# A change to a kernel

A Trainium2 kernel in raw Bass. Each change is traced through the code before it is run; then its result is given, and at the end why.

## The inputs

From the reference program:

~~~python
D_MODEL = 1024
BATCH = 1
SEQ = 1024
DEPTH = 2
CHUNK = 64
N_A = DEPTH // 2
N_B = DEPTH - N_A
HEAD_DIM = 64
H_A = D_MODEL // HEAD_DIM
D_ATT = H_A * HEAD_DIM
Q_BLOCK = 128
H_B = D_MODEL // HEAD_DIM
KV_B = 4
GROUP_B = H_B // KV_B
WINDOW = 128
N_WIN_CHUNKS = WINDOW // CHUNK
D_FF = 2816
CONV_W = 3
EPS = 1e-6
NEG = -1e30
kernel_name = "yoco_fox_swa_sink_convffn_adaln"
_drawn_inputs = setup_inputs
def setup_inputs(seed: int = 0) -> dict:
    key = jax.random.key(seed)
    ks = jax.random.split(key, 24)
    D = D_MODEL
    nrm = jax.random.normal
    f32 = jnp.float32
    return {
        "x": nrm(ks[0], (BATCH, SEQ, D), f32),
        "c": nrm(ks[1], (BATCH, D), f32),
        "ada_w": nrm(ks[2], (DEPTH, D, 6 * D), f32) * (0.5 * D ** -0.5),
        "ada_b": nrm(ks[3], (DEPTH, 6 * D), f32) * 0.02,
        "norm1_g": 1.0 + 0.02 * nrm(ks[4], (DEPTH, D), f32),
        "norm2_g": 1.0 + 0.02 * nrm(ks[5], (DEPTH, D), f32),
        "a_w_in": nrm(ks[6], (N_A, D, 3 * D_ATT + H_A), f32) * D ** -0.5,
        "a_b_f": 2.0 + 0.5 * nrm(ks[7], (N_A, H_A), f32),
        "a_w_o": nrm(ks[8], (N_A, D_ATT, D), f32) * D_ATT ** -0.5,
        "kv_ada_w": nrm(ks[9], (D, 2 * D), f32) * (0.5 * D ** -0.5),
        "kv_ada_b": nrm(ks[10], (2 * D,), f32) * 0.02,
        "kv_norm_g": 1.0 + 0.02 * nrm(ks[11], (D,), f32),
        "kv_w": nrm(ks[12], (D, 2 * KV_B * HEAD_DIM), f32) * D ** -0.5,
        "b_w_q": nrm(ks[13], (N_B, D, H_B * HEAD_DIM), f32) * D ** -0.5,
        "b_sinks": nrm(ks[14], (N_B, H_B), f32),
        "b_w_o": nrm(ks[15], (N_B, H_B * HEAD_DIM, D), f32) * (H_B * HEAD_DIM) ** -0.5,
        "ffn_w_up": nrm(ks[16], (DEPTH, D, 2 * D_FF), f32) * D ** -0.5,
        "ffn_conv_w": nrm(ks[17], (DEPTH, CONV_W, 2 * D_FF), f32) * CONV_W ** -0.5,
        "ffn_conv_b": nrm(ks[18], (DEPTH, 2 * D_FF), f32) * 0.02,
        "ffn_w_down": nrm(ks[19], (DEPTH, D_FF, D), f32) * D_FF ** -0.5,
        "final_g": 1.0 + 0.02 * nrm(ks[20], (D,), f32),
    }
def setup_inputs(seed=0):
    import zlib
    import numpy as np
    out = dict(_drawn_inputs(seed))
    spreads = {}
    factors = {'norm1_g': 8.0,
     'norm2_g': 6.618,
     'kv_ada_b': 8.0,
     'kv_norm_g': 8.0,
     'b_sinks': 4.38,
     'ffn_conv_b': 7.198,
     'final_g': 2.937}
    for name, (base, spread) in spreads.items():
        noise = np.random.default_rng([zlib.crc32(name.encode()), seed]).standard_normal(out[name].shape)
        drawn = base * np.exp(spread * noise) if base else spread * noise
        out[name] = __import__('jax').numpy.asarray(drawn.astype(out[name].dtype))
    for name, factor in factors.items():
        out[name] = (out[name] * factor).astype(out[name].dtype)
    return out
~~~

## The kernel

This version passes the check below. Parts that the changes do not touch are left out, as marked.

~~~python
from contextlib import ExitStack
import numpy as np
import concourse.bass as bass
from concourse import mybir
F32 = mybir.dt.float32
F32R = mybir.dt.float32r
ALU = mybir.AluOpType
ACT = mybir.ActivationFunctionType
P = 128
D = 1024
S = 1024
HALF = 512
KT = D // P
HD = 64
NH = D // HD
KV = 4
CH = 64
FF = 2816
FT = FF // P
NG = 4
EPS = 1e-6
NEG = -1e30
QSCALE = 1.0 / 8.0
W_ATT_A = 0
W_OUT_A = W_ATT_A + 6 * NG
W_FFN = [W_OUT_A + 8, 0]
W_KV = W_FFN[0] + 3 * FT
W_Q_B = W_KV + 4
W_OUT_B = W_Q_B + 8
W_FFN[1] = W_OUT_B + 8
W_TILES = W_FFN[1] + 3 * FT
RAW = 2
SPL = 3
M_SH1, M_SC1, M_G1, M_SH2, M_SC2, M_G2 = (8 * i for i in range(6))
M_L1 = 48
M_KV = 96
G_N1, G_N2, G_KV, G_FIN = 0, 16, 32, 40
TASKS = [(0, kb) for kb in range(4)] + [(1, kb) for kb in range(8)]
NT = len(TASKS)
LAG = 3
NP = 4
MAXIMA = [(i, 0) for i in range(8)] + [(i, 1) for i in range(4, 8)]
NM = len(MAXIMA)
MAX_V = [0, 0, 0, 3, 3, 3, 3, 0]
MAX_K = (1, 4, 7)
MAX_T = [[2, 1, 1, 1, 1, 1, 1, 2, 2, 0, 0, 0], [0, 0, 2, 1, 2, 1, 2, 1, 2, 1, 0, 0]]
MAX_T.append(MAX_T[0])
V_EARLY = 3
V_TASK = 4 * NT - V_EARLY
PREFACE = 16
FILL_1 = [2] * 16
FILL_1_FIRST = [2] * 8
FILL_2 = [0] * (2 * NT) + [1, 1, 1, 1, 1, 2] * 2 + [3, 2, 2, 2] * 2
PAIR_LOADS = {27: (0, 1, 2), 28: (3, 4), 30: (5,), 33: (6,)}
PAIR_SPLITS = {33: (0,), 34: (1,)}
PAIRS_BEHIND = list(range(2, 8))
OUT_BEHIND = list(range(7))
PAIRS = FT
NORMAL = 2
PRODUCTS = [("A11", "B11", 3), ("A12", "B21", 0), ("S1", "T1", 1), ("S2", "T2", 3), ("S4", "B22", 1),
            ("A22", "T4", 2), ("S3", "T3", 3)]
T_AT = {"T1": 0, "T3": 1, "T2": 2, "T4": 3}
BLOCKS = 4 * NORMAL + 9 * (PAIRS - NORMAL) + 4
ADA_PAIRS = list(range(3, 19))
def pair_block(p):
    return 4 * p if p < NORMAL else 4 * NORMAL + 9 * (p - NORMAL)
def pair_tile(p):
    return 2 * p if p < NORMAL else 2 * NORMAL + 3 * (p - NORMAL)
def last_block_of(t):
    if t < 2 * NORMAL:
        return [2, 3, 5, 7][t]
    if t >= 3 * FT - 2:
        return BLOCKS - 4 + 2 * (t - 3 * FT + 2) + 1
    return pair_block(NORMAL + (t - 2 * NORMAL) // 3) + [4, 5, 8][(t - 2 * NORMAL) % 3]
def half_block(it, half):
    p = 2 * it + 2 + half
    return pair_block(p) + 7 if p < PAIRS else BLOCKS - 4 + 2 * half
def up_count(layer, p, i):
    per_layer = 2 * NORMAL + 7 * (PAIRS - NORMAL)
    return per_layer * layer + (2 * p if p < NORMAL else 2 * NORMAL + 7 * (p - NORMAL)) + i + 1
def strassen_count(layer, p):
    return (PAIRS - NORMAL) * layer + p - NORMAL
def maxima_at(counts, at):
    a = sum(counts[:at])
    return range(a, a + counts[at])
def task_span(t):
    c, kb = TASKS[t]
    lo = max(kb * P, c * HALF)
    return lo, (c + 1) * HALF - lo
def qk_part(n):
    return (n % 2, n // 2) if n < 4 else (n % 4 // 2, n % 2)
def qk_pos(n):
    pair = n // 4
    if pair == 0:
        return 2 + n % 2
    return 6 * (pair // 2) + 4 * (pair % 2) + n % 4 // 2
def qk_steps(g, T):
    if T < 2 * NT:
        fill, done, first = (FILL_1, 0, 8 * g + 4) if g else (FILL_1_FIRST, PREFACE, 4)
    elif g < NG - 1:
        fill, done, first = FILL_2, 0, 8 * g + 8
    else:
        return []
    if T >= len(fill):
        return []
    a = done + sum(fill[:T])
    return [(first + i // KT, i % KT) for i in range(a, a + fill[T])]
def qk_done(g, T):
    return [n for n, k in (qk_steps(g, T - 1) if T else []) if k == KT - 1]
def program(nc, x_t, c_row, ada_t, mod_b, gains, w_stream, w_f, b_f, sinks, conv, ident, mask,
            stair, alibi, out_t):
    ctx = ExitStack()
    with ctx:
        base = (nc.sbuf_base + 63) // 64 * 64
        K_ = 1024
        def at(name, shape, dt, kb):
            return nc.alloc_sbuf_tensor_at(name, shape, dt, offset=base + int(kb * K_))
        def sem(name):
            return ctx.enter_context(nc.semaphore(name))
        H = at("H", [P, KT, 2, S], F32R, 0)
        Hf = at("Hf", [P, KT, 2, S], F32, 0)
        ada_raw0 = at("ada_raw0", [P, KT, 2, D], F32, 0)
        cb0 = at("cb0", [P, D], F32, 160)
        X = at("X", [P, KT, S], F32, 64)
        w_raw = at("w_raw", [P, RAW, 1024], F32, 96)
        w_spl = at("w_spl", [P, SPL, 2, 1024], F32R, 104)
        QS = [at(f"QS{i}", [P, 2, S], F32R, kb) for i, kb in enumerate((64, 80))]
        QM = [at(f"QM{i}", [P, 2, S], F32R, kb) for i, kb in enumerate((72, 88))]
        KS = [at(f"KS{i}", [P, 2, S], F32R, kb) for i, kb in enumerate((128, 144))]
        KL = [at(f"KL{i}", [P, 2, S], F32R, kb) for i, kb in enumerate((136, 152))]
        V = at("V", [P, KT, 2, 6, HD], F32R, 160)
        negF = at("negF", [P, 2, S], F32, 184)
        PH = [at(f"PH{i}", [P, HALF], F32R, 192 + 2 * i) for i in range(NP)]
        PF = [at(f"PF{i}", [P, HALF], F32, 200 + 2 * i) for i in range(NP)]
        PL = [at(f"PL{i}", [P, HALF], F32R, 200 + 2 * i) for i in range(NP)]
        O_st = at("O_st", [P, S], F32, 208)
        rec = at("rec", [P, HALF], F32, 212)
        ada_raw_o = at("ada_raw_o", [P, 2, 4, D], F32, 160)
        cbO = at("cbO", [P, D], F32, 204)
        O_rawA = at("O_rawA", [P, 4, S], F32, 128)
        wvg = at("wvg", [P, KT, 2, 272], F32R, 128)
        zb = at("zb", [P, 8, 16], F32, 205.5)
        za = at("za", [P, 8, 16], F32, 206)
        ze = at("ze", [P, 8, 16], F32, 206.5)
        zl = at("zl", [P, 8, 16], F32, 207)
        lf = at("lf", [P, 8, 16], F32, 207.5)
        wf_raw = at("wf_raw", [P, KT, 16], F32, 204)
        tri = at("tri", [P, P], F32, 204.5)
        mask_f = at("mask_f", [P, P], F32, 205)
        nF16 = at("nF16", [16, S], F32, 200)
        sq = at("sq", [P, 2, S], F32, 145)
        ss = at("ss", [P, S], F32, 156)
        rstd = at("rstd", [P, S], F32, 180)
        tn = at("tn", [P, 2, S], F32, 184)
        hf = at("hf", [P, 2, S], F32, 192)
        TB = at("TB", [P, 4, 2, 4, HALF], F32R, 128)
        TBf = at("TBf", [P, 4, 2, 4, HALF], F32, 128)
        tnF = at("tnF", [P, 2, S], F32, 192)
        rstdF = at("rstdF", [P, S], F32, 200)
        T13 = at("T13", [P, 2, HALF], F32, 204)
        T24 = at("T24", [P, 2, HALF], F32, 210)
        cV = at("cV", [P, 2, S], F32, 192)
        cG = at("cG", [P, S], F32, 200)
        sU = at("sU", [P, HALF], F32, 204)
        s5 = at("s5", [P, HALF], F32, 206)
        S3f = at("S3f", [P, HALF], F32, 208)
        ada_raw_f = at("ada_raw_f", [P, 2, HALF], F32, 210)
        cbF = at("cbF", [P, HALF], F32, 214)
        PAD = CH
        KSB = at("KSB", [P, KV, PAD + S], F32R, 128)
        KLB = at("KLB", [P, KV, PAD + S], F32R, 145)
        VB = at("VB", [P, 8, KV, 2, HD], F32R, 162)
        VBs = at("VBs", [P, 8, KV, 2, HD], F32R, 64)
        QB = at("QB", [P, 2, S // CH, 2, CH], F32R, 80)
        PB = [at(f"PB{i}", [P, 4, P], F32, kb) for i, kb in enumerate((178, 180, 196))]
        PTB = [at(f"PTB{i}", [P, 2, 512], F32R, kb) for i, kb in enumerate((182, 200))]
        bias_s = at("bias_s", [P, 8, P], F32, 186)
        O_stB = [at(f"O_stB{i}", [P, S], F32, kb) for i, kb in enumerate((190, 204))]
        O_tmpB = at("O_tmpB", [P, 4, CH], F32, 194)
        CB = 215.5
        mask_r = at("mask_r", [P, P], F32R, CB + 0.0)
        id_r = at("id_r", [P, P], F32R, CB + 0.5)
# ... lines 183 to 204 left out
        BK = [ctx.enter_context(nc.psum_tensor(f"bank{i}", [P, 4, HALF], F32)) for i in range(2)]
        def bank(i, lo=0, hi=HALF):
            return BK[i // 4][:, i % 4, lo:hi]
        def pair(i):
            return BK[i // 4][:, i % 4:i % 4 + 2, :].rearrange("p a b -> p (a b)")
        PV_BANK, PJ_BANK = 6, 7
        dO = nc.dram_tensor("scratch_o", [8, P, S], F32).ap()
        dX = nc.dram_tensor("scratch_x", [KT, P, S], F32).ap()
        dF = nc.dram_tensor("scratch_f", [16, S], F32).ap()
        dC = nc.dram_tensor("scratch_c", [1, D], F32).ap()
# ... lines 215 to 318 left out
        NORM_IN = [None, (wo_ev, 0), (dn_ev, 80), (wo_ev, 8), (dn_ev, 88 + 80)]
        MODS = [(G_N1, M_SC1, M_SH1), (G_N2, M_SC2, M_SH2), (G_KV, M_KV + 8, M_KV),
                (G_N1 + 8, M_L1 + M_SC1, M_L1 + M_SH1), (G_N2 + 8, M_L1 + M_SC2, M_L1 + M_SH2)]
        def tile_order(pos):
            return pos - 3 * FT * sum(pos >= w0 + 3 * FT for w0 in W_FFN)
        def block_at(layer, b, part, lo=0, hi=HALF):
            u = (W_FFN[layer] + b // 2) % SPL
            return w_spl[:, u, part, b % 2 * HALF + lo:b % 2 * HALF + hi]
        def raw_at(layer, tile, half):
            return w_raw[:, (W_FFN[layer] + tile) % RAW, half * HALF:half * HALF + HALF]
        def raw_value(layer, tile):
            return 16 * ((W_FFN[layer] + tile) // RAW + 1)
        def weight_source(layer, p, name):
            t = pair_tile(p)
            if name == "S3":
                return S3f[:]
            return raw_at(layer, t + (name in ("S1", "A22")), int(name in ("A12", "S4", "A22")))
        def hid_at(it, s, part):
            if it == FT // 2 - 1:
                return TB[:, 2, part, 2 * s:2 * s + 2, :]
            return H[:, 2 * s:2 * s + 2, part, HALF:S]
        def hf_at(k):
            return TBf[:, k % 4, 0, 2 * (k // 4):2 * (k // 4) + 2, :].rearrange("p a b -> p (a b)")
        def q_bank(hp, hh):
            return 6 + hh if hp else hh
# ... lines 344 to 346 left out
            def load(pos, u, free):
                if free is not None:
                    sp.wait_ge(w_ready, free)
                sp.dma_start(w_raw[:, u % RAW, :], w_stream[pos]).then_inc(raw_in[u % RAW], 16)
# ... lines 351 to 413 left out
            def tile(pos):
                for layer, w0 in enumerate(W_FFN):
                    if 0 <= pos - (w0 + 3 * FT) < SPL:
                        pool.wait_ge(b_used, BLOCKS * (layer + 1) - 6 + 2 * (pos - (w0 + 3 * FT)) + 2)
                        split(pos, pos, 16 * (pos // RAW + 1), None)
                        return
                split(pos, pos, 16 * (pos // RAW + 1), tile_order(pos) - SPL + 1)
            def ffn(layer):
                w0, n0 = W_FFN[layer], BLOCKS * layer
                def low(b, src):
                    pool.wait_ge(b_hi, n0 + b + 1)
                    for q in (0, 256):
                        last = pool.tensor_tensor(block_at(layer, b, 1, q, q + 256), src[:, q:q + 256],
                                                  block_at(layer, b, 0, q, q + 256).bitcast(F32), ALU.subtract)
                    last.then_inc(b_ready, 1)
                def blocks(dst, x, y, op):
                    for q in (0, 256):
                        last = pool.tensor_tensor(dst[:, q:q + 256], x[:, q:q + 256], y[:, q:q + 256], op)
                    last.then_inc(s_sum, 1)
                def raw(t):
                    pool.wait_ge(raw_in[(w0 + t) % RAW], raw_value(layer, t))
# ... lines 435 to 478 left out
        def _(pe):
# ... lines 480 to 488 left out
            def h_cols(lo, n):
                return lambda k, part: H[:, k, part, lo:lo + n]
            def w_tile(u):
                return lambda k, part: w_spl[:, u % SPL, part, k * P:k * P + P]
            def over_partitions(src, first, last_one, release=0, released=w_used):
                for hh in range(2):
                    last = pe.matmul(bank(hh), ones[:], src[:, hh * HALF:hh * HALF + HALF], start=first, stop=last_one)
                    if hh == 0 and release:
                        last.then_inc(released, release)
                last.then_inc(sum_ps, 1)
            def square_sum(n, release=0, released=w_used):
                pe.wait_ge(ss_done, 7 * n)
                over_partitions(ss, True, False, release, released)
                pe.wait_ge(sq_done, 8 * n + 8)
                over_partitions(sq[:, 1], False, True)
# ... lines 504 to 550 left out
            def v_step(g, tt, between=True):
# ... lines 552 to 555 left out
                else:
                    pe.wait_ge(v_lo, 8 * g + tt - 1)
                maxima = list(maxima_at(MAX_V, tt)) if between else []
                for k in range(KT):
                    last = product(bank(6 + tt % 2, 0, 256), lambda k, a: H[:, k, a, tt * P:tt * P + P],
# ... lines 561 to 593 left out
            def turn_max(h):
                pe.wait_ge(nm_done, 3 * h + 3)
                pe.transpose(bank(0, 0, P)[0:16], nmx[h % 2][:], id_f[:]).then_inc(mt_ps, 1)
# ... lines 597 to 651 left out
            for g in range(NG):
# ... lines 653 to 656 left out
                for T in range(4 * NT):
                    hl, t = T // NT, T % NT
                    score(g, T)
                    if T >= LAG:
                        value(g, T - LAG)
                    maxima = list(maxima_at(MAX_T[hl], t)) if hl < 3 else []
                    steps = qk_steps(g, T)
                    while maxima or steps:
# ... lines 665 to 674 left out
            def out_step(layer, m, k, release=0):
                for hh in range(2):
                    last = product(bank(4 + 2 * ((m + layer) % 2) + hh), w_tile([W_OUT_A, W_OUT_B][layer] + m),
                                   h_cols(hh * HALF, HALF), [k], release=release * (hh == 0))
                if k == KT - 1:
                    last.then_inc(wo_ps, 1)
            def out_tile(layer, m):
                pe.wait_ge(w_ready, tile_order([W_OUT_A, W_OUT_B][layer] + m) + 1)
                if m >= 2:
                    pe.wait_ge(wo_ev, 8 * layer + m - 1)
                for k in range(KT):
                    if m == 0:
                        pe.wait_ge(o_lo, 8 * layer + k + 1)
                    out_step(layer, m, k, int(k == 0 and m > 0))
            def out_first(ks):
                for k in ks:
                    if k == 0:
                        pe.wait_ge(w_ready, tile_order(W_OUT_B) + 1)
                        pe.wait_ge(qB_lo, 16)
                    pe.wait_ge(o_lo, 8 + k + 1)
                    out_step(1, 0, k, int(k == 0))
            def out_two():
                out_first(OUT_BEHIND)
                pe.wait_ge(w_ready, tile_order(W_OUT_B + 1) + 1)
                pe.wait_ge(o_addB, 64)
                for k in range(KT - 1):
                    out_step(1, 1, k)
                out_first([KT - 1])
                out_step(1, 1, KT - 1, 1)
            def ffn(layer):
                w0, n0 = W_FFN[layer], BLOCKS * layer
                used = [0]
                def first_of(mm):
                    if used[0]:
                        mm.then_inc(b_used, used[0])
                    used[0] = 0
# ... lines 711 to 753 left out
                        if name == "S4":
                            pe.wait_ge(u_copy, 4 * n + 2)
                        if name == "S3":
                            pe.wait_ge(u_copy, 4 * n + 3)
                        for k in range(4):
                            if right in T_AT:
                                mov = lambda y: TB[:, k, y, T_AT[right], :]
                            else:
                                k0, h0 = 4 * (right[1] == "2"), HALF * (right[2] == "2")
                                mov = lambda y: H[:, k0 + k, y, h0:h0 + HALF]
                            last = three(bank(b), pair_block(p) + i, k, mov, k == 0 and name in ("A11", "A12", "S1", "A22"),
                                         k == 3, k == 0)
                        last.then_inc(up_ps, 1)
                        used[0] = 1
                def down(it, half):
                    b = half_block(it, half)
                    pe.wait_ge(b_ready, n0 + b + 2)
                    for m in range(4 * half, 4 * half + 4):
                        if it == 0 and m == 0:
                            pe.wait_ge(cv2, 2 * FT * layer + 4)
                        elif it or m >= 2:
                            pe.wait_ge(dn_ev, 88 * layer + 8 * it + m - 1)
                        for hh in range(2):
                            for s in range(2):
                                if m + hh == 0:
                                    pe.wait_ge(hid_lo, FT * layer + 2 * it + s + 1)
                                last = three(bank(4 + 2 * (m % 2) + hh), b + s, m % 4,
                                             lambda y: hid_at(it, s, y)[:, hh, :], s == 0, s == 1, m % 4 + hh + s == 0)
                        last.then_inc(dn_ps, 1)
                    used[0] = 2
                first_pair()
                second_pair()
                for p in range(NORMAL, PAIRS):
                    it, half = (p - NORMAL) // 2, p % 2
                    seven(p)
                    down(it, half)
                down(FT // 2 - 1, 0)
                down(FT // 2 - 1, 1)
                return used[0]
            for m in range(8):
                out_tile(0, m)
            square_sum(1, 1)
            square_sum(2, ffn(0), b_used)
            pe.wait_ge(w_ready, tile_order(W_KV + 1) + 1)
            for k in range(KT):
                pe.wait_ge(h_lo, 16 + k + 1)
                for n in range(4):
                    last = product(bank(n), w_tile(W_KV + n // 2), h_cols((n % 2) * HALF, HALF), [k])
                    if k == KT - 1:
                        last.then_inc(kb_ps, 1)
            for k in range(KT):
                if k % 4 == 0:
                    pe.wait_ge(w_ready, tile_order(W_KV + 2 + k // 4) + 1)
                for tt in range(8):
                    for a, b in ((0, 0), (0, 1), (1, 0)):
                        last = pe.matmul(bank(4 + tt // 2, tt % 2 * 256, tt % 2 * 256 + 256),
                                         H[:, k, a, tt * P:tt * P + P],
                                         w_spl[:, (W_KV + 2 + k // 4) % SPL, b, (k % 4) * 256:(k % 4) * 256 + 256],
                                         start=(k == 0 and a + b == 0 and tt % 2 == 0),
                                         stop=(k == KT - 1 and a == 1), skip_group_check=True)
                        if k % 4 == 0 and tt + a + b == 0:
                            last.then_inc(w_used, 1 if k else 2)
                last.then_inc(vk_ps, 1)
            def q_quarter(hp, qd):
                if qd == 0:
                    pe.wait_ge(w_ready, tile_order(W_Q_B + hp) + 1)
                if qd % 2 == 0 and 2 * hp + qd // 2 >= 2:
                    pe.wait_ge(qB_lo, 2 * hp + qd // 2 - 1)
                for k in range(4 * (qd % 2), 4 * (qd % 2) + 4):
                    if hp == 0 and qd < 2:
                        pe.wait_ge(h_lo, 24 + k + 1)
                    last = product(bank(q_bank(hp, qd // 2)), w_tile(W_Q_B + hp), h_cols(qd // 2 * HALF, HALF), [k],
                                   release=int(qd == 0 and k == 0))
                if qd % 2:
                    last.then_inc(qB_ps, 1)
            def scores_b(u):
                hp, qd = u // 4, u % 4
                if qd == 0:
                    pe.wait_ge(qB_lo, 2 * hp + 2)
                if u >= 2:
                    pe.wait_ge(sB_read, u - 1)
                for j in range(4):
                    n = 4 * qd + j
                    q = QB[:, hp % 2, n, :, :].rearrange("p e q -> p (e q)")
                    pe.matmul(bank(u % 2, j * P, j * P + P), q, KSB[:, hp // 2, n * CH:n * CH + P],
                              start=True, stop=False)
                    last = pe.matmul(bank(u % 2, j * P, j * P + P), q, KLB[:, hp // 2, n * CH:n * CH + P],
                                     start=False, stop=True)
                last.then_inc(sB_ps, 1)
            def turn_b(u):
                pe.wait_ge(pB, u + 1)
                if u >= 2:
                    pe.wait_ge(ptB_lo, u - 1)
                for j in range(4):
                    last = pe.transpose(bank(2 + u % 2, j * P, j * P + P), PB[u % 3][:, j, :], id_f[:])
                last.then_inc(tB_ps, 1)
            def values_b(u):
                hp, qd = u // 4, u % 4
                g = hp // 2
                pe.wait_ge(ptB_lo, u + 1)
                if u >= 2:
                    pe.wait_ge(o_addB, 2 * (u - 1))
                for j in range(4):
                    n = 4 * qd + j
                    v = (VB if n % 2 else VBs)[:, n // 2, g, :, :].rearrange("p a b -> p (a b)")
                    for part in range(2):
                        last = pe.matmul(bank(4 + u % 2, j * P, j * P + P), v, PTB[u % 2][:, part, j * P:j * P + P],
                                         start=(part == 0), stop=(part == 1))
                last.then_inc(pvB_ps, 1)
            pe.wait_ge(kb_lo, 2)
            for qd in range(4):
                q_quarter(0, qd)
            pe.wait_ge(kb_lo, 8)
            q_quarter(1, 0)
            for u in range(35):
                if u < 32:
                    scores_b(u)
                if u == 3:
                    pe.wait_ge(vs_in, 48)
                if 2 <= u <= 33:
                    turn_b(u - 2)
                if u >= 3:
                    values_b(u - 3)
                if u < 27:
                    q_quarter((u + 1) // 4 + 1, (u + 1) % 4)
            out_two()
            for m in range(2, 8):
                out_tile(1, m)
            square_sum(3, 1)
            ffn(1)
            square_sum(4)
        @block.scalar
        def _(act):
            def squares(n):
                def one(k):
                    if n == 0:
                        act.wait_ge(x_in[k // 2], 16)
                    else:
                        s_, v_ = NORM_IN[n]
                        act.wait_ge(s_, v_ + k + 1)
                    if k >= 2:
                        act.wait_ge(ss_done if n else sum_ps, 7 * (n - 1) + k - 1 if n else k - 1)
                    nc.scalar.activation(sq[:, k % 2], X[:, k], ACT.Square).then_inc(sq_done, 1)
                return one
            def root(n):
                dst = rstdF if n in (1, 3) else rstd
                nc.scalar.preload_act_table_set("natural_log_exp_and_others")
                act.wait_ge(sum_ps, 8 + 2 * n)
                nc.scalar.activation(dst[:], pair(0), ACT.Ln, bias=eps_s[:], scale=1.0 / D).then_inc(rt_done, 1)
                act.wait_ge(rt_done, n + 1)
                nc.scalar.activation(dst[:], dst[:], ACT.Exp, scale=-0.5).then_inc(rs_done, 1)
            def modulate(hn, used=None):
                sh = MODS[hn][2]
                for k in range(KT):
                    act.wait_ge(t_done, 8 * hn + k + 1)
                    if k >= 2 and hn not in (1, 4):
                        act.wait_ge(h_lo, 8 * hn + k - 1)
                    a, b = coef[:, 8 * hn + k:8 * hn + k + 1], mods[:, sh + k:sh + k + 1]
                    dst, src = (hf_at(k), tnF[:, k % 2]) if hn in (1, 4) else (hf[:, k % 2], tn[:, k % 2])
                    nc.scalar.activation(dst, src, ACT.Identity, scale=a, bias=b)
                    if used is not None:
                        act.wait_ge(used, k + 1)
                    nc.scalar.activation(H[:, k, 0], src, ACT.Identity, scale=a, bias=b).then_inc(h_hi, 1)
            act.dma_start(cb0[:], c_row[0:1, :].partition_broadcast(P)[:, 0, :]).then_inc(c_in, 16)
            for dst, src in ((modb, mod_b), (gain, gains), (id_f, ident), (bf_s, b_f), (sink_s, sinks), (conv_s, conv)):
                act.dma_start(dst[:], src).then_inc(const_in, 16)
            for dst, src in ((wf_raw, w_f), (tri, stair[:, 0:P]), (mask_f, mask)):
                act.dma_start(dst[:], src).then_inc(gate_in, 16)
            act.wait_ge(c_in, 16)
            nc.scalar.activation(cb0[:], cb0[:], ACT.Silu).then_inc(cact_done, 1)
            act.wait_ge(cact_done, 1)
            act.dma_start(dC, cb0[0:1, :]).then_inc(c_out, 16)
            act.wait_ge(set_done, 1)
            act.wait_ge(const_in, 16 * 6)
            nc.scalar.activation(id_r[:], id_f[:], ACT.Copy).then_inc(id_done, 1)
            for k in range(8):
                squares(0)(k)
            root(0)
            act.wait_ge(gate_in, 48)
            nc.scalar.activation(mask_r[:], mask_f[:], ACT.Copy)
            nc.scalar.activation(wvg[:, :, 0, 256:272], wf_raw[:], ACT.Copy).then_inc(const_r, 1)
            modulate(0)
            def load_negf(h):
                act.dma_start(negF[:, h % 2, :], dF[h:h + 1, :].partition_broadcast(P)[:, 0, :]
                              ).then_inc(nf_in[h % 2], 16)
            def load_ada(m):
                if m < 8:
                    if m >= 2:
                        act.wait_ge(ada_step, ADA_1 + 4 * (m - 1))
                    act.dma_start(ada_raw_o[:, m % 2], ada_t.rearrange("b p k -> p b k")[:, M_G1 + m:M_G2 + m + 1:8]
                                  ).then_inc(adao_in[m % 2], 16)
            def qk_high(n, e):
                pp, (is_k, hh) = n // 4 % 2, qk_part(n)
                act.wait_ge(qk_ps, n + 1)
                rows = bank(4 + n if n < 4 else 6 + n % 2)[64 * e:64 * e + 64]
                cols = slice(hh * HALF, hh * HALF + HALF)
                if is_k:
                    nc.scalar.activation(KS[pp][64:128, e, cols], rows, ACT.Copy)
                    nc.scalar.activation(KS[pp][0:64, e, cols], rows, ACT.Copy).then_inc(qk_hi, 1)
                else:
                    nc.scalar.activation(QM[pp][0:64, e, cols], rows, ACT.Copy, scale=QSCALE)
                    nc.scalar.activation(QS[pp][0:64, e, cols], rows, ACT.Copy, scale=QSCALE).then_inc(qk_hi, 1)
            def v_high(g, j):
                b, tt = (6 + j % 2, j) if g else ((4 + j) % 8, (4 + j) % 8)
                act.wait_ge(v_ps, 8 * g + (j if g else tt) + 1)
                if g:
                    act.wait_ge(pv_ps, 4 * NT * g - 7 + j)
                nc.scalar.activation(V[:, tt, :, 0:3:2, :], bank(b, 0, 256).rearrange("p (a e d) -> p a e d", a=2, e=2),
                                     ACT.Copy).then_inc(v_hi, 1)
            def exp_task(g, T):
                h, n_task = 4 * g + T // NT, 4 * NT * g + T
                c, kb = TASKS[T % NT]
                n = task_span(T % NT)[1]
                act.wait_ge(s_ps, n_task + 1)
                if n_task >= NP:
                    act.wait_ge(pv_ps, n_task - NP + 1)
                nc.scalar.activation(PF[n_task % NP][:, 0:n], bank(4 + n_task % 2, 0, n), ACT.Exp,
                                     bias=negFT[:, kb, h:h + 1]).then_inc(p_exp, 1)
            def high_task(g, T):
                n_task = 4 * NT * g + T
                n = task_span(T % NT)[1]
                act.wait_ge(p_exp, n_task + 1)
                nc.scalar.activation(PH[n_task % NP][:, 0:n], PF[n_task % NP][:, 0:n], ACT.Copy).then_inc(p_hi, 1)
            def log_sums(chunk):
                h, c = chunk // 2, chunk % 2
                act.wait_ge(pv_ps, NT * h + 4 + 8 * c)
                if chunk >= 2:
                    act.wait_ge(o_add, chunk - 1)
                e = h % 2
                nc.scalar.activation(rec[64 * c:64 * c + 64, :], bank(2 + chunk % 2)[64 - 64 * e:128 - 64 * e],
                                     ACT.Ln).then_inc(o_ln, 1)
            def inverse_sums(chunk):
                c = chunk % 2
                act.wait_ge(o_ln, chunk + 1)
                nc.scalar.activation(rec[64 * c:64 * c + 64, :], rec[64 * c:64 * c + 64, :], ACT.Exp,
                                     scale=-1.0).then_inc(o_rec, 1)
            def send_head(h):
                act.wait_ge(o_add, 2 * (h + 1))
                e = h % 2
                act.dma_start(dO[h // 2, 64 * e:64 * e + 64, :], O_st[64 * e:64 * e + 64, :]).then_inc(o_out[e], 16)
            def behind(g, T):
                for chunk in range(8 * g, 8 * g + 7):
                    step = T - NT * (chunk // 2 - 4 * g) - 3 - 8 * (chunk % 2)
                    if step == LAG + 1:
                        log_sums(chunk)
                    if step == LAG + 2:
                        inverse_sums(chunk)
                    if step == LAG + 5 and chunk % 2 and chunk < 2 * 14:
                        send_head(chunk // 2)
            def load_o(k):
                for e in range(2):
                    act.wait_ge(o_out[e], 16 * (k + 1))
                act.dma_start(O_rawA[:, k % 4], dO[k]).then_inc(o_in[k % 4], 16)
            def o_high(k):
                act.wait_ge(o_in[k % 4], 16 * (k // 4 + 1))
                nc.scalar.activation(H[:, k, 0], O_rawA[:, k % 4], ACT.Copy).then_inc(o_hi, 1)
# ... lines 1010 to 1084 left out
                def t_high(kk, which):
                    act.wait_ge(tt_f, 12 * layer + 3 * kk + (1 if which == 0 else 3))
                    nc.scalar.activation(TB[:, kk, 0, 2 * which:2 * which + 2, :], (T13, T24)[which][:],
                                         ACT.Copy).then_inc(tt_hi, 1)
# ... lines 1089 to 1106 left out
                def next_high(p, i):
                    if p + 1 < PAIRS:
                        block_high(p + 1, i)
                    elif i < 4:
                        block_high(p, 9 + i)
                def u_copy_of(p, i, dst, b, sums):
                    act.wait_ge(up_ps, up_count(layer, p, i))
                    if sums:
                        act.wait_ge(c_sum, sums)
                    nc.scalar.activation(dst[:], bank(b), ACT.Copy).then_inc(u_copy, 1)
# ... lines 1117 to 1124 left out
                def silu(p):
                    act.wait_ge(cv2, 2 * (FT * layer + p) + 1)
                    nc.scalar.activation(cG[:], cG[:], ACT.Silu).then_inc(silu_done, 1)
# ... lines 1128 to 1165 left out
                    def load(i):
                        if ADA_PAIRS[0] <= p <= ADA_PAIRS[-1] + 1:
                            load_ada(8 * (p - ADA_PAIRS[0]) + i + 2)
                    if p == ADA_PAIRS[0]:
                        load_ada(0)
                        load_ada(1)
                    block_high(p, 4)
                    block_high(p, 5)
                    if p > ADA_PAIRS[0]:
                        load(-2)
                        load(-1)
                    if p == NORMAL:
                        act.wait_ge(tt_lo, 8 * layer + 8)
                    u_copy_of(p, 0, sU, 3, n)
                    block_high(p, 6)
                    load(0)
                    if p % 2 == 0:
                        high((p - 2) // 2, 0)
                        high((p - 2) // 2, 1)
                    block_high(p, 7)
                    u_copy_of(p, 2, s5, 1, None)
                    block_high(p, 8)
                    load(1)
                    load(2)
                    u_copy_of(p, 3, sU, 3, n + 1)
                    next_high(p, 0)
                    next_high(p, 1)
                    act.wait_ge(c_sum, n + 2)
                    tap(p, 0, pair(0))
                    load(3)
                    next_high(p, 2)
                    u_copy_of(p, 6, sU, 3, n + 2)
                    load(4)
                    if p == PAIRS - 1:
                        high(FT // 2 - 1, 0)
                    else:
                        next_high(p, 3)
                    act.wait_ge(c_sum, n + 4)
                    tap(p, 1, pair(2))
                    silu(p)
                    load(5)
                block_high(PAIRS - 1, 12)
                high(FT // 2 - 1, 1)
            squares(1)(7)
            root(1)
            modulate(1)
            ffn(0)
            for k in range(8):
                squares(2)(k)
            act.dma_start(dX.rearrange("k p s -> p k s"), X[:]).then_inc(x_out, 16)
            root(2)
            modulate(2)
            for n in range(4):
                act.wait_ge(kb_ps, n + 1)
                for e in range(2):
                    rows = bank(n)[64 * e:64 * e + 64]
                    gk = 2 * (n // 2) + e
                    cols = slice(PAD + n % 2 * HALF, PAD + n % 2 * HALF + HALF)
                    nc.scalar.activation(KSB[64:128, gk, cols], rows, ACT.Copy)
                    last = nc.scalar.activation(KSB[0:64, gk, cols], rows, ACT.Copy)
                last.then_inc(kb_hi, 1)
            modulate(3, vk_ps)
            act.wait_ge(vk_ps, 8)
            for b in range(4):
                nc.scalar.activation(VB[:, 2 * b:2 * b + 2, :, 0, :],
                                     bank(4 + b).rearrange("p (t h d) -> p t h d", t=2, h=4),
                                     ACT.Copy).then_inc(kb_hi, 1)
            act.wait_ge(x_out, 16)
            act.wait_ge(h_lo, 32)
            act.wait_ge(kb_lo, 8)
            act.dma_start(VBs[64:128].bitcast(F32), VB[0:64].bitcast(F32)).then_inc(vs_in, 16)
            act.dma_start(VBs[0:64, 1:8].bitcast(F32), VB[64:128, 0:7].bitcast(F32)).then_inc(vs_in, 16)
            act.dma_start(bias_s[:], alibi).then_inc(vs_in, 16)
            def q_high(hp, hh):
                act.wait_ge(qB_ps, 2 * hp + hh + 1)
                for e in range(2):
                    rows = bank(q_bank(hp, hh))[64 * e:64 * e + 64].rearrange("p (n q) -> p n q", q=CH)
                    last = nc.scalar.activation(QB[0:64, hp % 2, 8 * hh:8 * hh + 8, e, :], rows, ACT.Copy,
                                                scale=QSCALE)
                last.then_inc(qB_hi, 1)
            q_high(0, 0)
            q_high(0, 1)
            def send_pair(hp):
                act.wait_ge(o_addB, 8 * hp + 8)
                for e in range(2):
                    act.dma_start(dO[hp, 64 * e:64 * e + 64, :], O_stB[hp % 2][64 * e:64 * e + 64]
                                  ).then_inc(o_outB[hp % 2][e], 16)
            def load_pair(k):
                if k == 0:
                    act.wait_ge(qB_ps, 16)
                for e in range(2):
                    act.wait_ge(o_outB[k % 2][e], 16 * (k // 2 + 1))
                act.dma_start(Hf[:, k, 1], dO[k]).then_inc(ob_in[k], 16)
            def pair_high(k):
                act.wait_ge(ob_in[k], 16)
                nc.scalar.activation(H[:, k, 0], Hf[:, k, 1], ACT.Copy).then_inc(o_hi, 1)
            for u in range(35):
                if 2 <= u <= 33:
                    v = u - 2
                    act.wait_ge(tB_ps, v + 1)
                    if v >= 2:
                        act.wait_ge(pvB_ps, v - 1)
                    nc.scalar.activation(PTB[v % 2][:, 0], bank(2 + v % 2), ACT.Copy).then_inc(ptB_hi, 1)
                if u >= 7 and u % 4 == 3:
                    send_pair(u // 4 - 1)
                if u >= 3:
                    v = u - 3
                    act.wait_ge(pvB_ps, v + 1)
                    for e in range(2):
                        if 2 * v + e >= 2:
                            act.wait_ge(o_addB, 2 * v + e - 1)
                        src = bank(4 + v % 2)[64 - 64 * e:128 - 64 * e].rearrange("p (n e q) -> p n e q", e=2, q=CH)
                        nc.scalar.activation(O_tmpB[64 * e:64 * e + 64], src[:, :, e, :], ACT.Copy).then_inc(o_tmpB, 1)
                if u < 32:
                    hp = u // 4
                    act.wait_ge(mB, u + 1)
                    for j in range(4):
                        nc.scalar.activation(PB[u % 3][:, j, :], PB[u % 3][:, j, :], ACT.Exp,
                                             bias=nmB[:, u % 2, j:j + 1], accum_out=dnB[:, u % 2, j:j + 1])
                    nc.scalar.activation(esB[:, u % 2], nmB[:, u % 2], ACT.Exp,
                                         bias=sink_s[:, hp:hp + 1]).then_inc(expB, 1)
                if u < 27 and u % 2 == 0:
                    q_high((u + 1) // 4 + 1, (u + 1) % 4 // 2)
                for k in PAIR_LOADS.get(u, ()):
                    load_pair(k)
                for k in PAIR_SPLITS.get(u, ()):
                    pair_high(k)
            send_pair(7)
            for k in PAIRS_BEHIND[:2]:
                pair_high(k)
            load_pair(7)
            for k in PAIRS_BEHIND[2:-1]:
                pair_high(k)
            for j in range(4):
                act.dma_start(X[:, 2 * j:2 * j + 2], dX.rearrange("k p s -> p k s")[
                    :, 2 * j:2 * j + 2]).then_inc(x_in[j], 16)
            pair_high(7)
            for k in range(8):
                squares(3)(k)
            root(3)
            modulate(4)
            ffn(1)
            for k in range(8):
                squares(4)(k)
            root(4)
            for k in range(8):
                act.wait_ge(t_done, 40 + k + 1)
                if k >= 2:
                    act.wait_ge(y_out[k % 2], 16 * (k // 2))
                nc.scalar.activation(hf[:, k % 2], tn[:, k % 2], ACT.Copy,
                                     scale=gain[:, G_FIN + k:G_FIN + k + 1]).then_inc(y_done, 1)
                act.wait_ge(y_done, k + 1)
                act.dma_start(out_t[k], hf[:, k % 2]).then_inc(y_out[k % 2], 16)
            for e in range(2):
                act.wait_ge(y_out[e], 64)
        @block.vector
        def _(dve):
            V_ = nc.vector
            def add_squares(n):
                def one(k):
                    dve.wait_ge(sq_done, 8 * n + k + 1)
                    if k == 0:
                        V_.tensor_copy(ss[:], sq[:, 0]).then_inc(ss_done, 1)
                    else:
                        dve.wait_ge(ss_done, 7 * (n - 1) + k)
                        V_.tensor_tensor(ss[:], ss[:], sq[:, k % 2], ALU.add).then_inc(ss_done, 1)
                return one
            def coefficients(hn):
                gc, sc, _ = MODS[hn]
                V_.scalar_tensor_tensor(coef[:, 8 * hn:8 * hn + 8], mods[:, sc:sc + 8], 1.0, gain[:, gc:gc + 8],
                                        ALU.add, ALU.mult)
            def scaled(hn, k, free):
                if k >= 2:
                    dve.wait_ge(free, (8 * hn if hn < 5 else 0) + k - 1)
                dst, by = (tnF, rstdF) if hn in (1, 4) else (tn, rstd)
                V_.tensor_tensor(dst[:, k % 2], X[:, k], by[:], ALU.mult).then_inc(t_done, 1)
            def low(hn, k):
                dve.wait_ge(h_hi, 8 * hn + k + 1)
                src = hf_at(k) if hn in (1, 4) else hf[:, k % 2]
                V_.tensor_tensor(H[:, k, 1], src, H[:, k, 0].bitcast(F32), ALU.subtract).then_inc(h_lo, 1)
            def modulate(hn):
                for k in range(KT + 1):
                    if k < KT:
                        scaled(hn, k, h_hi)
                    if k:
                        low(hn, k - 1)
            def row_dot(raw, cb, begin, col):
                V_.tensor_tensor_reduce(raw, raw, cb, 1.0, begin, ALU.mult, ALU.add, col).then_inc(ada_step, 1)
            def mod_row(raw, cb, b):
                row_dot(raw, cb, modb[:, b:b + 1], mods[:, b:b + 1])
            V_.memset(eps_s[:], EPS)
            V_.memset(one_s[:], 1.0)
            V_.memset(ones[:], 1.0).then_inc(set_done, 1)
            dve.wait_ge(cact_done, 1)
            dve.wait_ge(id_done, 1)
            def first_mods(kt):
                dve.wait_ge(ada0_in[kt], 16)
                for i in range(2):
                    mod_row(ada_raw0[:, kt, i], cb0[:], KT * i + kt)
                dve.wait_ge(ada_step, 2 * kt + 2)
                V_.scalar_tensor_tensor(coef[:, kt:kt + 1], mods[:, M_SC1 + kt:M_SC1 + kt + 1], 1.0,
                                        gain[:, G_N1 + kt:G_N1 + kt + 1], ALU.add, ALU.mult)
            for k in range(KT + 1):
                if k < KT:
                    first_mods(k)
                    if k == 0:
                        dve.wait_ge(rs_done, 1)
                    scaled(0, k, h_hi)
                if k == 0:
                    dve.wait_ge(const_r, 1)
                    V_.tensor_tensor(wvg[:, :, 1, 256:272], wf_raw[:], wvg[:, :, 0, 256:272].bitcast(F32),
                                     ALU.subtract).then_inc(vg_in, 1)
                if k:
                    low(0, k - 1)
            V_.tensor_tensor(sel[0:16, :], id_f[0:16, 0:8], id_f[0:16, 8:16], ALU.add)
            for b in range(2):
                V_.memset(QM[b][64:128].bitcast(F32), 0.0)
            def v_low(g, j):
                b, tt = (6 + j % 2, j) if g else ((4 + j) % 8, (4 + j) % 8)
                dve.wait_ge(v_hi, 8 * g + j + 1)
                V_.tensor_tensor(V[:, tt, :, 3:6:2, :], bank(b, 0, 256).rearrange("p (a e d) -> p a e d", a=2, e=2),
                                 V[:, tt, :, 0:3:2, :].bitcast(F32), ALU.subtract).then_inc(v_lo, 1)
            dve.wait_ge(v_ps, 8)
            for b in range(2):
                V_.tensor_tensor(zb[:, 4 * b:4 * b + 4, :], BK[b][:, :, 256:272],
                                 bf_s[:, None, :].to_broadcast([P, 4, 16]), ALU.add).then_inc(z_v, 1)
            dve.wait_ge(z_v, 2)
            V_.scalar_tensor_tensor(za[:], zb[:], -1.0, zb[:], ALU.mult, ALU.max).then_inc(z_v, 1)
            v_low(0, 0)
            v_low(0, 1)
            dve.wait_ge(z_v, 3)
            V_.tensor_scalar(zb[:], zb[:], 0.0, None, ALU.min).then_inc(z_v, 1)
            dve.wait_ge(z_v, 4)
            dve.wait_ge(z_a, 2)
            V_.tensor_tensor(lf[:], zb[:], zl[:], ALU.subtract).then_inc(z_v, 1)
            for j in range(2, 8):
                v_low(0, j)
            def qk_low(n, e):
                pp, (is_k, hh) = n // 4 % 2, qk_part(n)
                dve.wait_ge(qk_hi, 2 * n + e + 1)
                rows = bank(4 + n if n < 4 else 6 + n % 2)[64 * e:64 * e + 64]
                cols = slice(hh * HALF, hh * HALF + HALF)
                if is_k:
                    V_.tensor_tensor(KL[pp][0:64, e, cols], rows, KS[pp][0:64, e, cols].bitcast(F32),
                                     ALU.subtract).then_inc(qk_lo, 1)
                else:
                    V_.scalar_tensor_tensor(QS[pp][64:128, e, cols], rows, QSCALE, QS[pp][0:64, e, cols].bitcast(F32),
                                            ALU.mult, ALU.subtract).then_inc(qk_lo, 1)
            def row_max(h, c):
                i, half = MAXIMA[c]
                k0 = half * HALF
                n = min(HALF, (i + 1) * P - k0)
                dve.wait_ge(m_ps, NM * h + c + 1)
                if c == 0:
# ... lines 1420 to 1432 left out
            def max_rows(h):
                dve.wait_ge(mt_ps, h + 1)
                V_.tensor_tensor(QM[h // 2 % 2][64:80, h % 2, :].rearrange("p (i q) -> p i q", i=8),
                                 bank(0, 0, P)[0:16][:, None, :].to_broadcast([16, 8, P]),
                                 sel[0:16, :, None].to_broadcast([16, 8, P]), ALU.mult).then_inc(m_rows, 1)
            def low_task(g, T):
                n_task = 4 * NT * g + T
                n = task_span(T % NT)[1]
                dve.wait_ge(p_hi, n_task + 1)
                V_.tensor_tensor(PL[n_task % NP][:, 0:n], PF[n_task % NP][:, 0:n], PH[n_task % NP][:, 0:n].bitcast(F32),
                                 ALU.subtract).then_inc(p_lo, 1)
            def normalize(chunk):
                h, c = chunk // 2, chunk % 2
                e = h % 2
                dve.wait_ge(o_rec, chunk + 1)
                if c == 0 and h >= 2:
                    dve.wait_ge(o_out[e], 16 * (h // 2))
                V_.tensor_tensor(O_st[64 * e:64 * e + 64, c * HALF:c * HALF + HALF], bank(2 + chunk % 2)[64 * e:64 * e + 64],
                                 rec[64 * c:64 * c + 64, :], ALU.mult).then_inc(o_add, 1)
            def behind(g, T):
                for chunk in range(8 * g, 8 * g + 7):
                    if T - NT * (chunk // 2 - 4 * g) - 3 - 8 * (chunk % 2) == LAG + 3:
                        normalize(chunk)
            def mods_of_tile(m):
                dve.wait_ge(adao_in[m % 2], 16 * (m // 2 + 1))
                if m == 0:
                    dve.wait_ge(cbo_in, 16)
                for i in range(4):
                    mod_row(ada_raw_o[:, m % 2, i], cbO[:], M_G1 + KT * i + m)
            def o_low(k):
                dve.wait_ge(o_hi, k + 1)
                V_.tensor_tensor(H[:, k, 1], O_rawA[:, k % 4], H[:, k, 0].bitcast(F32), ALU.subtract).then_inc(o_lo, 1)
# ... lines 1465 to 1560 left out
                def gated(p):
                    dve.wait_ge(silu_done, FT * layer + p + 1)
                    dve.wait_ge(cv2, 2 * (FT * layer + p) + 2)
                    V_.tensor_tensor(cV[:, p % 2], cV[:, p % 2], cG[:], ALU.mult).then_inc(prod, 1)
                def low_part(it, s):
                    dve.wait_ge(hid_hi, FT * layer + 2 * it + s + 1)
                    V_.tensor_tensor(hid_at(it, s, 1), cV[:, s].rearrange("p (a b) -> p a b", a=2),
                                     hid_at(it, s, 0).bitcast(F32), ALU.subtract).then_inc(hid_lo, 1)
                def sum_of(p, i, copies, b, op, kept):
                    dve.wait_ge(up_ps, up_count(layer, p, i))
                    dve.wait_ge(u_copy, 4 * strassen_count(layer, p) + copies)
                    if op == ALU.subtract:
                        V_.tensor_tensor(bank(b), kept[:], bank(b), op).then_inc(c_sum, 1)
                    else:
                        V_.tensor_tensor(bank(b), bank(b), kept[:], op).then_inc(c_sum, 1)
                def residual(it, m):
                    dve.wait_ge(dn_ps, d0 + 8 * it + m + 1)
                    if it:
                        dve.wait_ge(dn_ev, d0 + 8 * it + m - 7)
                    V_.scalar_tensor_tensor(X[:, m], pair(4 + 2 * (m % 2)), mods[:, gc + m:gc + m + 1], X[:, m],
                                            ALU.mult, ALU.add).then_inc(dn_ev, 1)
                def half_residual(p, i):
                    residual((p - NORMAL) // 2, 4 * (p % 2) + i)
                def mod_half(j):
                    b, half = M_L1 + j % 64, j // 64
                    dve.wait_ge(adaf_in[j % 2], 16 * (j // 2 + 1))
                    if j % 64 == 0:
                        dve.wait_ge(cbf_in, 16 * (half + 1))
                    first = mods_a[:, j % 64:j % 64 + 1]
                    row_dot(ada_raw_f[:, j % 2], cbF[:], first if half else modb[:, b:b + 1], mods[:, b:b + 1] if half else first)
# ... lines 1591 to 1598 left out
                    def step(i):
                        if with_ada:
                            mod_half(8 * (p - ADA_PAIRS[0]) + i)
# ... lines 1602 to 1663 left out
            def q_low(hp, hh):
                dve.wait_ge(qB_hi, 2 * hp + hh + 1)
                ch = slice(8 * hh, 8 * hh + 8)
                for e in range(2):
                    rows = bank(q_bank(hp, hh))[64 * e:64 * e + 64].rearrange("p (n q) -> p n q", q=CH)
                    last = V_.scalar_tensor_tensor(QB[64:128, hp % 2, ch, e, :], rows, QSCALE,
                                                   QB[0:64, hp % 2, ch, e, :].bitcast(F32), ALU.mult, ALU.subtract)
                last.then_inc(qB_lo, 1)
# ... lines 1672 to 1674 left out
            def pair_low(k):
                dve.wait_ge(o_hi, 8 + k + 1)
                V_.tensor_tensor(H[:, k, 1], Hf[:, k, 1], H[:, k, 0].bitcast(F32), ALU.subtract).then_inc(o_lo, 1)
            for u in range(35):
# ... lines 1679 to 1711 left out
                if u >= 3:
# ... lines 1713 to 1717 left out
                    for e in range(2):
# ... lines 1719 to 1721 left out
                        V_.tensor_tensor(dst, src[:, :, e, :], O_tmpB[64 * e:64 * e + 64], ALU.add).then_inc(o_addB, 1)
                for k in PAIR_SPLITS.get(u, ()):
                    pair_low(k)
            for k in PAIRS_BEHIND:
                pair_low(k)
            out_proj(1)
# ... lines 1728 to 1734 left out
INPUTS = ["x_t", "c_row", "ada_t", "mod_b", "gains", "w_stream", "w_f", "b_f", "sinks", "conv",
# ... lines 1736 to 1739 left out
    def stationary(w, m):
        return w[:, m * P:m * P + P].reshape(KT, P, P).transpose(1, 0, 2).reshape(P, 1024)
    def moving(w, n0):
        t = w[:, n0:n0 + 256].reshape(2, 4, P, 256).transpose(0, 2, 1, 3).reshape(2, P, 1024)
        return [t[0], t[1]]
# ... lines 1745 to 1788 left out
def kernel(**inputs):
# ... lines 1790 to 1794 left out
    for name in INPUTS:
        v = np.ascontiguousarray(laid[name])
        arrays[f"in_{name}"] = v
        args.append(nc.dram_tensor(f"in_{name}", v.shape, mybir.dt.from_np(v.dtype), kind="ExternalInput").ap())
    args.append(nc.dram_tensor("out_0", (KT, P, S), F32, kind="ExternalOutput").ap())
# ... lines 1800 to 1803 left out
~~~

## The check

Each version is built for the chip and then run in the instruction-level simulator with its race detector on. The run must end, and the outputs must be finite and agree with the reference within bounds. A version can fail by a data race, a semaphore race, a deadlock, NaN or inf, wrong values, a read of memory that it has not written, or a refusal by the build. The simulator fills memory that was never written with NaN and refuses most reads of bytes that still belong to an earlier tile. The race detector takes semaphore waits and drains, with what follows from them, as order. Queue order serves between TensorE's matmuls and transposes, except in the row-tile case below; on another engine it does not order a compute instruction's write after an earlier compute instruction's read, whatever the distance. It also counts as data races, when nothing orders them, two engines on one PSUM bank and 32-partition quadrant, reads included; two matmuls from different row tiles of one tiling mode into one bank and quadrant; and two Pool instructions in which different Q7 cores both read or both write the same 16 partitions, the cores being counted from each operand's start partition. A wait on an engine's compute instruction covers its earlier compute instructions. Most reads of SBUF or PSUM bytes last written under another tensor's name are refused, padding included.

## Change 1, to the kernel above

~~~diff
--- before.py
+++ after.py
@@ -52,9 +52,10 @@
 FILL_1_FIRST = [2] * 8
 FILL_2 = [0] * (2 * NT) + [1, 1, 1, 1, 1, 2] * 2 + [3, 2, 2, 2] * 2
 PAIR_LOADS = {27: (0, 1, 2), 28: (3, 4), 30: (5,), 33: (6,)}
-PAIR_SPLITS = {33: (0,), 34: (1,)}
-PAIRS_BEHIND = list(range(2, 8))
-OUT_BEHIND = list(range(7))
+PAIR_SPLITS = {28: (0,), 29: (1,), 30: (2,), 31: (3,), 32: (4,), 33: (5,)}
+OUT_BESIDE = {30: (0,), 31: (1,), 32: (2,), 33: (3,), 34: (4, 5)}
+PAIRS_BEHIND = [6, 7]
+OUT_BEHIND = [6]
 PAIRS = FT
 NORMAL = 2
 PRODUCTS = [("A11", "B11", 3), ("A12", "B21", 0), ("S1", "T1", 1), ("S2", "T2", 3), ("S4", "B22", 1),
@@ -876,6 +877,7 @@
                     values_b(u - 3)
                 if u < 27:
                     q_quarter((u + 1) // 4 + 1, (u + 1) % 4)
+                out_first(OUT_BESIDE.get(u, ()))
             out_two()
             for m in range(2, 8):
                 out_tile(1, m)
~~~

### Trace

1. The diff, in order.
 - `PAIR_SPLITS` goes from `{33: (0,), 34: (1,)}` to pairs 0..5 at u = 28..33. It touches H, Hf, `ob_in`, `o_hi`, `o_lo` on the scalar and vector queues.
 - `OUT_BESIDE` is new: k = 0, 1, 2, 3 at u = 30..33, and 4, 5 at u = 34.
 - `PAIRS_BEHIND` goes from `[2..7]` to `[6, 7]`.
 - `OUT_BEHIND` goes from `[0..6]` to `[6]`.
 - Second hunk: `out_first(OUT_BESIDE.get(u, ()))` at the end of each u on PE. It touches banks 6 and 7, `w_ready`, `qB_lo`, `o_lo`, `w_used`.

2. PSUM of the new matmuls. `out_step(1, 0, k)` uses bank 4 + 2*((0+1)%2) + hh = 6 and 7. In the loop scores use 0 and 1, turns 2 and 3, values 4 and 5, and `q_bank` gives 6 and 7 for odd hp. Could a q read still be in bank 6 or 7 at u = 30? The last `q_quarter` is at u = 26, (7, 3), and k = 0 waits `qB_lo` 16, the vector engine's last read of those banks; each `q_low` itself waits `qB_hi`. The banks are free. The start flag belongs to other banks than the groups in 0..5, so no accumulation is cleared.

3. Weights. `pe.wait_ge(w_ready, tile_order(W_OUT_B) + 1)` stands before k = 0. By `tile_order(pos) - SPL + 1`, the split needs a release of the q tile three places back, given at the first matmul of a later q tile, already issued by u = 24. The wait can be met.

4. H overwritten earlier: does `pair_high(0)` at u = 28 overwrite H that the q matmuls still read? `load_pair(0)` at u = 27 waits `qB_ps` 16, so every q matmul has finished; `pair_high(0)` follows its `ob_in[0]`. Later pairs come after that same scalar wait. Closed.

5. Loads against splits inside the loop. Loads: 0, 1, 2 at 27; 3, 4 at 28; 5 at 30; 6 at 33. The scalar loop runs loads before splits in one u. Split 3 at 31, 4 at 32, 5 at 33 all follow their loads. `send_pair(5)` is at u = 27 and `send_pair(6)` at u = 31, so loads 5 and 6 have their senders ahead.

6. PE waits inside the loop. At u = 30, `o_lo` 9 comes from `pair_low(0)` at vector u = 28, which needs only PE work through u = 28. At u = 33, k = 3 needs `o_lo` 12, from u = 31. At u = 34, k = 5 needs `o_lo` 14, from vector u = 33, whose values are `values_b(30)`, issued by PE at u = 33. No cycle there.

7. After the loop the scalar queue reads:
 - `send_pair(7)`
 - `for k in PAIRS_BEHIND[:2]: pair_high(k)`
 - `load_pair(7)`
 - `for k in PAIRS_BEHIND[2:-1]: pair_high(k)`
 - the four X loads
 - `pair_high(7)`.
 The old slices gave [2, 3] and [4, 5, 6]. With `[6, 7]`, `[:2]` is [6, 7] and `[2:-1]` is empty. So the queue is `pair_high(6)`, `pair_high(7)`, `load_pair(7)`, X loads, `pair_high(7)` again.

8. Can the first `pair_high(7)` get through? It begins with `act.wait_ge(ob_in[7], 16)`. The printed increment is `act.dma_start(Hf[:, k, 1], dO[k]).then_inc(ob_in[k], 16)` in `load_pair`. `PAIR_LOADS` holds 0..6 only, so the sole load of 7 is the one queued behind this wait on the same engine. `ob_in[7]` stays 0 when the wait is reached, and the scalar engine's queue cannot step past it. The engine waits on its own later instruction.

9. What follows on the others. `pair_high(6)` completes, giving `o_hi` 15 in all. The vector engine runs `pair_low(6)` and stops in `pair_low(7)` at `o_hi` 16. PE runs `out_first([6])`, then m = 1 with k = 0..6 in banks 4 and 5 after `o_addB` 64, and stops in `out_first([KT - 1])` at `o_lo` 16. Nothing else raises `ob_in[7]`.

10. Is an earlier race possible? The new reads H[:, k] by PE follow `o_lo` 8+k+1. `o_low` and `pair_low` wait the matching `o_hi`, `pair_low` in order 0..7. The new writes lie in the bytes of steps 2 and 4. None is exposed. `product`, `score` and `out_proj` are partly left out and do not bear on the scalar order.

11. Weighing. The self-wait on `ob_in[7]` holds on every schedule; the in-loop waits and banks close. The forecast is a hang with the scalar engine at `pair_high(7)` ahead of `load_pair(7)`.

Verdict before the run: it deadlocks (chance of passing: 2 in 100).

### Result

The version deadlocked.

~~~text
DeadlockException: Deadlock detected!
simulate(): machine quiescent with 40 timeline(s) still parked — deadlock:
  core 0 I-12048: parked on SemWait { wait: SyncWait { sync_type: semaphore, id: 184, ant_name: Some("o_lo"), wait_mode: sem_ge_imm, wait_value: Some(16), wait_reg: None }, receive_overhead_ns: 29 }
  core 0 I-19286: parked on SemWait { wait: SyncWait { sync_type: semaphore, id: 182, ant_name: Some("ob_in7"), wait_mode: sem_ge_imm, wait_value: Some(16), wait_reg: None }, receive_overhead_ns: 8 }
  core 0 I-1971: parked on SemWait { wait: SyncWait { sync_type: semaphore, id: 104, ant_name: Some("w_used"), wait_mode: sem_ge_imm, wait_value: Some(45), wait_reg: None }, receive_overhead_ns: 35 }
~~~

## Trying a fix

Steps 7 and 8 found this fault: the message's `ob_in7` wait for 16 is the scalar engine in the early `pair_high(7)`, and the `o_lo` wait for 16 is step 9's TensorE stop. The slices must keep pair 7 behind `load_pair(7)` and split it once.

~~~diff
--- before.py
+++ after.py
@@ -1294,9 +1294,7 @@
                     pair_high(k)
             send_pair(7)
-            for k in PAIRS_BEHIND[:2]:
+            for k in PAIRS_BEHIND[:-1]:
                 pair_high(k)
             load_pair(7)
-            for k in PAIRS_BEHIND[2:-1]:
-                pair_high(k)
             for j in range(4):
                 act.dma_start(X[:, 2 * j:2 * j + 2], dX.rearrange("k p s -> p k s")[
~~~

The scalar tail becomes `send_pair(7)`, `pair_high(6)`, `load_pair(7)`, the X loads and one `pair_high(7)`, so `o_hi` and `o_lo` reach 16 in order. The X loads still follow the wait for `o_addB` 64. The run already got TensorE past the loop to `o_lo` 16, so the in-loop waits close. What remains is a race in left-out lines, or wrong values that the hang hid; both look unlikely. Chance of passing: 91 in 100.

The patched version passed the check.

The run confirms that the hang is cured in the simulator, with the in-loop waits intact; the patched version was not run on a chip. All of `PAIR_SPLITS` and `OUT_BESIDE` stays, and no wait is added. The dropped second loop was empty for `[6, 7]`. By the printed code, moving `load_pair(7)` straight behind `send_pair(7)` and keeping a single `pair_high(7)` behind it would also remove the self-wait; that form was not run.

## Why change 1 failed

The deciding rule is that a queue cannot pass its own wait to reach the instruction that satisfies it, and the order of the two is read from the code. Before the change the six-entry list made `[:2]` equal [2, 3] and `[2:-1]` equal [4, 5, 6], which kept 7 out of both. A chip would hang too; the Trainium skill's page on debugging hangs names unsatisfiable semaphore waits as a cause.

The trace in hindsight. Steps 7 and 8 decided it: the slices and the sole increment of `ob_in[7]`.

Step 2 is incomplete in "`q_bank` gives 6 and 7 for odd hp": `return 6 + hh if hp else hh` gives 6 and 7 for every hp from 1 to 7, and 0 and 1 for hp 0. Its conclusion stands, since the last quarter, (7, 3), is at u = 26 and `qB_lo` 16 covers them all.

The patched version keeps the earlier splits and the matmuls of `OUT_BESIDE`, so its pass settles for the simulator the in-loop waits and bank use of steps 2 to 6. Steps 2 and 3 rest partly on the left-out `product` and `split`, and step 6 on vector lines of the loop that are left out.

To carry over. When a list that other code slices by position is changed, recompute every slice, and check that no wait stands ahead, on its own queue, of an instruction whose increment it needs.
